# A change to a kernel

A Trainium2 kernel in raw Bass. Each change is traced through the code before it is run; then its result is given, and at the end why.

## The inputs

From the reference program:

~~~python
D_MODEL = 1024
BATCH = 1
SEQ = 1024
DEPTH = 1
MEM_LEN = 256
HEAD_DIM = 64
SWA_HEADS = 8
SWA_KV_HEADS = 2
WINDOW = 128
BLOCK = 128
N_BUCKETS = 32
MAX_DISTANCE = 128
GLA_HEADS = 4
GLA_DK = 32
GLA_DV = 64
GLA_RANK = 16
GLA_TAU = 16.0
GLA_CHUNK = 32
MEM_HEADS = 4
D_FF = 2816
EPS = 1e-6
SWA_Q_W = SWA_HEADS * HEAD_DIM
SWA_KV_W = SWA_KV_HEADS * HEAD_DIM
GLA_QK_W = GLA_HEADS * GLA_DK
GLA_V_W = GLA_HEADS * GLA_DV
MEM_Q_W = MEM_HEADS * HEAD_DIM
MIX_W = SWA_Q_W + GLA_V_W + MEM_Q_W
IN_SIZES = (SWA_Q_W, SWA_KV_W, SWA_KV_W, GLA_QK_W, GLA_QK_W, GLA_V_W, GLA_V_W, GLA_RANK, MEM_Q_W)
IN_W = SWA_Q_W + 2 * SWA_KV_W + 2 * GLA_QK_W + 2 * GLA_V_W + GLA_RANK + MEM_Q_W
kernel_name = "hymba_swa_sink_gla_memxattn_macaron"
_drawn_inputs = setup_inputs
def setup_inputs(seed: int = 0) -> dict:
    key = jax.random.key(seed)
    ks = jax.random.split(key, 24)
    L, D = DEPTH, D_MODEL
    return {
        "x": _normal(ks[0], (BATCH, SEQ, D), 1.0),
        "mem": _normal(ks[1], (BATCH, MEM_LEN, D), 1.0),
        "ffn1_norm": _gain(ks[2], (L, D)),
        "ffn1_w_gate": _normal(ks[3], (L, D, D_FF), D ** -0.5),
        "ffn1_w_up": _normal(ks[4], (L, D, D_FF), D ** -0.5),
        "ffn1_w_down": _normal(ks[5], (L, D_FF, D), D_FF ** -0.5),
        "mix_norm": _gain(ks[6], (L, D)),
        "mem_norm": _gain(ks[7], (L, D)),
        "w_in": _normal(ks[8], (L, D, IN_W), D ** -0.5),
        "w_mem_kv": _normal(ks[9], (L, D, 2 * MEM_Q_W), D ** -0.5),
        "swa_q_norm": _gain(ks[10], (L, HEAD_DIM)),
        "swa_k_norm": _gain(ks[11], (L, HEAD_DIM)),
        "swa_sinks": _normal(ks[12], (L, SWA_HEADS), 0.5),
        "rel_bias": _normal(ks[13], (N_BUCKETS, SWA_HEADS), 0.2),
        "gla_w_gate_up": _normal(ks[14], (L, GLA_RANK, GLA_QK_W), GLA_RANK ** -0.5),
        "gla_b_gate": _normal(ks[15], (L, GLA_QK_W), 0.01),
        "gla_out_norm": _gain(ks[16], (L, GLA_DV)),
        "mem_q_norm": _gain(ks[17], (L, HEAD_DIM)),
        "mem_k_norm": _gain(ks[18], (L, HEAD_DIM)),
        "w_out": _normal(ks[19], (L, MIX_W, D), MIX_W ** -0.5),
        "ffn2_norm": _gain(ks[20], (L, D)),
        "ffn2_w_gate": _normal(ks[21], (L, D, D_FF), D ** -0.5),
        "ffn2_w_up": _normal(ks[22], (L, D, D_FF), D ** -0.5),
        "ffn2_w_down": _normal(ks[23], (L, D_FF, D), D_FF ** -0.5),
    }
def setup_inputs(seed=0):
    import zlib
    import numpy as np
    out = dict(_drawn_inputs(seed))
    spreads = {}
    factors = {'mem_norm': 8.0,
     'swa_q_norm': 8.0,
     'swa_k_norm': 8.0,
     'swa_sinks': 64.0,
     'rel_bias': 13.095,
     'gla_b_gate': 43.909,
     'gla_out_norm': 11.306,
     'mem_q_norm': 8.0,
     'mem_k_norm': 8.0,
     'ffn2_norm': 3.103}
    for name, (base, spread) in spreads.items():
        noise = np.random.default_rng([zlib.crc32(name.encode()), seed]).standard_normal(out[name].shape)
        drawn = base * np.exp(spread * noise) if base else spread * noise
        out[name] = __import__('jax').numpy.asarray(drawn.astype(out[name].dtype))
    for name, factor in factors.items():
        out[name] = (out[name] * factor).astype(out[name].dtype)
    return out
~~~

## The kernel

This version passes the check below. Parts that the changes do not touch are left out, as marked.

~~~python
from contextlib import ExitStack
import itertools
import numpy as np
import concourse.bass as bass
from concourse import mybir
F32 = mybir.dt.float32
F32R = mybir.dt.float32r
U8 = mybir.dt.uint8
ALU = mybir.AluOpType
ACT = mybir.ActivationFunctionType
AX = mybir.AxisListType
P = 128
# ... lines 13 to 15 left out
HALF = 512
# ... lines 17 to 20 left out
KB = 1024
# ... lines 22 to 41 left out
HEAD_GROUPS = 4 * len(HEAD_PARTS) // 2
DOWN_STEPS = PAIRS * len(DOWN_PRODUCTS)
PROJ = ["v", "gv0", "gv1", "glr", "gk", "gq", "mv0", "mv1", "mk0", "mk1", "k",
        "q0", "q1", "q2", "q3", "mq0", "mq1", "gg0", "gg1"]
def split_product(nc, out, w_hi, w_lo, x_hi, x_lo, first, last, resumed=False):
    nc.tensor.matmul(out, w_hi, x_hi, start=first, stop=False, skip_group_check=resumed)
    nc.tensor.matmul(out, w_hi, x_lo, start=False, stop=False, skip_group_check=resumed)
    return nc.tensor.matmul(out, w_lo, x_hi, start=False, stop=last, skip_group_check=resumed)
def build(nc, x_in, mem_in, w_gate1, w_up1, w_down1, w_proj, w_mem, w_out, w_gate2, w_up2, w_down2, gains_in,
          mem_gain_in, head_gains_in, sinks_in, rel_bias_in, bucket_of_in, gate_up_in, gate_bias_in,
          masks_in, ident_in, head_ones_in, out):
    ctx = ExitStack()
    with ctx:
        sb = lambda name, shape, dt=F32: ctx.enter_context(nc.sbuf_tensor(name, shape, dt))
        sem = lambda name: ctx.enter_context(nc.semaphore(name))
        def phase(*tensors):
            with ExitStack() as stack:
# ... lines 59 to 65 stand in the diff
        head_gains = sb("head_gains", [P, 5])
        sinks = sb("sinks", [P, SWA_HEADS])
        gate_bias = sb("gate_bias", [P, P])
        head_of = sb("head_of", [P, GLA_HEADS])
        diag_of = sb("diag_of", [P, NB, GLA_HEADS])
        gate_up_w = sb("gate_up_w", [GLA_RANK, P])
        masks = sb("masks", [P, SPLITS, HEAD], U8)
        rstd_tok = sb("rstd_tok", [P, KT + 2])
        places = itertools.count()
        def place(at, *tensors):
            skip = [(f"skip{next(places)}", [P, at // 4], F32)] if at else []
            return phase(*skip, *tensors)[len(skip):]
        xT, hT_hi, hT_lo = place(0, ("xT", [P, KT, T], F32), ("hT_hi", [P, KT, T], F32R), ("hT_lo", [P, KT, T], F32R))
        qg, kg = zip(*[place((48 + 32 * i) * KB, (f"qg{i}", [P, SPLITS, P], F32), (f"kg{i}", [P, SPLITS, P], F32))
                       for i in range(2)])
        state_heads = place(55 * KB, ("state_heads", [P, GLA_HEADS, GLA_DV], F32))[0]
        tanh_of = place(87 * KB, ("tanh_of", [P, 2, P], F32))[0]
        kg_first = place(196 * KB, ("kg_first", [P, SPLITS, P], F32))[0]
        glu, rstd = place(196 * KB, ("glu", [P, NHALF, HALF], F32), ("rstd", [P, T], F32))
# ... lines 85 to 87 left out
        x_dram = nc.dram_tensor("x_dram", (D, T), F32, kind="Internal").ap()
        his, los, raws = ({}, {}), ({}, {}), ({}, {})
        for f, order in enumerate((PARTS, PARTS[4::-1] + PARTS[5:])):
            for c, r in enumerate(order):
                his[f][r], los[f][r] = place((32 + 16 * c) * KB, (f"hi{r}_{f}", [P, KK, HALF], F32R),
                                             (f"lo{r}_{f}", [P, KK, HALF], F32R))
                raws[f][r] = place((40 + 16 * c) * KB, (f"raw{r}_{f}", [P, KK, HALF], F32))[0]
            los[f]["B22"] = place(24 * KB, (f"loB22_head{f}", [P, KK, HALF], F32R))[0]
            his[f]["B12"], los[f]["B12"] = his[f][("T4", "T2")[f]], his[f]["T3"]
        raws[1]["T1"] = place(112 * KB, ("rawT1_first", [P, KK, HALF], F32))[0]
        ring8 = place(196 * KB, ("ring8", [P, 2, HALF], F32R))[0]
        ring, w_raw = place(144 * KB, ("ring", [P, RING, 2, HALF], F32R), ("w_raw", [P, 2, 4, HALF], F32))
        ring_raw = place(144 * KB, ("ring_raw", [P, RING, 2, HALF], F32))[0]
        down_raw = place(144 * KB, ("down_raw", [P, DOWN_RING, 2, HALF], F32))[0]
        down_ring = place(144 * KB, ("down_ring", [P, DOWN_RING, 2, HALF], F32R))[0]
        wd = [dict(zip(("11", "21", "22", "12"), place(32 * KB, *[(f"wd{q}", [P, PAIRS, HALF], F32)
                                                                  for q in ("11", "21", "22", "12")]))),
              dict(zip(("22", "21", "11"), place(46 * KB, *[(f"wd{q}_mirrored", [P, PAIRS, HALF], F32)
                                                            for q in ("22", "21", "11")])))]
        wd12_mirrored = (place(32 * KB, ("wd12_low", [P, 7, HALF], F32))[0],
                         place(112 * KB, ("wd12_high", [P, PAIRS - 7, HALF], F32))[0])
        G11, U11, act11 = place(188 * KB, ("G11", [P, HALF], F32), ("U11", [P, HALF], F32), ("act11", [P, HALF], F32))
        (G12, U12, G22, U22, G21, act22, act21, act12, actT1, actT2, actT3, actT4) = place(0, *[
            (n, [P, HALF], F32) for n in ("G12", "U12", "G22", "U22", "G21", "act22", "act21", "act12",
                                          "actT1", "actT2", "actT3", "actT4")])
        squares = {0: place(128 * KB, ("squares0", [P, KT, HALF], F32))[0],
                   1: place(80 * KB, ("squares1", [P, KT, HALF], F32))[0]}
        rel_bias, bucket_of = place(188 * KB, ("rel_bias", [N_BUCKETS + 1, SWA_HEADS], F32),
                                    ("bucket_of", [N_BUCKETS + 1, ROW], F32))
        bias_row = place(194 * KB, ("bias_row", [SWA_HEADS, ROW], F32))[0]
        masks_f, spans_raw = place(120 * KB, ("masks_f", [P, LEVELS, P], F32), ("spans_raw", [P, LEVELS, P], F32))
        memT, memT_hi, memT_lo = place(96 * KB, ("memT", [P, KT, MEM], F32), ("memT_hi", [P, KT, MEM], F32R),
                                       ("memT_lo", [P, KT, MEM], F32R))
        qT, mqT = place(96 * KB, ("qT", [P, 4, T], F32), ("mqT", [P, 2, T], F32))
        kT, mkT, mv, vg, gqk, log_a, ggT = place(
            144 * KB, ("kT", [P, T], F32), ("mkT", [P, 2, MEM], F32), ("mv", [P, 2, 2 * P], F32),
            ("vg", [P, NB, 3 * P], F32), ("gqk", [P, 2, T], F32), ("log_a", [P, NB, P], F32), ("ggT", [P, 2, T], F32))
        p_hi, p_lo = place(120 * KB, ("p_hi", [P, 3, D], F32R), ("p_lo", [P, 3, D], F32R))
        p_raw = place(184 * KB, ("p_raw", [P, 3, D], F32))[0]
        (PT1, spans, Pg1, A_T0, A_T1, decays, edges, k_hat_tok, state, span_end, chunk_decay, row_max, shift, sink_shift,
         sink_exp, row_sum, row_inv) = place(
            120 * KB,
            ("PT1", [P, 2, HALF], F32), ("spans", [P, SPLITS + 1, P], F32), ("Pg1", [P, 4, 2 * P], F32),
            ("A_T0", [P, GLA_HEADS, P], F32), ("A_T1", [P, GLA_HEADS, P], F32),
            ("decays", [P, SPLITS + 2, P], F32), ("edges", [P, 2, 2, P], F32), ("k_hat_tok", [P, P], F32),
            ("state", [P, GLA_DV], F32), ("span_end", [P, NB], F32), ("chunk_decay", [P, NB], F32),
# ... lines 134 to 139 stand in the diff
        ps = ctx.enter_context(nc.psum_tensor("ps", [P, 8, HALF], F32))
        BANK_X, BANK_Y, BANK_BIAS, BANK_WARM, BANK_NORM = (0, 2), (1, 3), 4, 5, 6
        WARM = 10
        DOWN_X, DOWN_Y = 4, 0
        NPROJ = len(PROJ)
        MEM_UNITS = ["mk0", "mk1", "mv0", "mv1"]
        X_UNITS = [n for n in PROJ if n not in MEM_UNITS]
        gains_scaled, masks_ready = sem("gains_scaled"), sem("masks_ready")
        mem_landed, bias_stored, bias_landed = sem("mem_landed"), sem("bias_stored"), sem("bias_landed")
        gains_landed, rel_bias_landed = sem("gains_landed"), sem("rel_bias_landed")
        bias_row_summed, bias_row_ready = sem("bias_row_summed"), sem("bias_row_ready")
        p_landed = [sem(f"p_landed{i}") for i in range(3)]
# ... lines 152 to 162 stand in the diff
            "scored probs_ready inverted scaled turned pt_ready values_done shifted sums_ready").split()]
        (biased, swa_hi_ready, swa_lo_ready, mem_y_hi_ready, mem_y_lo_ready, spans_landed, span_summed, decay_ready, q_gated,
         k_gated, edge_ready, diag_set, level_ready, level_taken, k_hat_turned, k_hat_copied, kv_ready, state_ready,
         state_spread, o_ready, o_copied) = [sem(n) for n in (
            "biased swa_hi_ready swa_lo_ready mem_y_hi_ready mem_y_lo_ready spans_landed span_summed decay_ready q_gated "
            "k_gated edge_ready diag_set level_ready level_taken k_hat_turned k_hat_copied kv_ready state_ready "
            "state_spread o_ready o_copied").split()]
        const_landed = sem("const_landed")
        const_set = sem("const_set")
        x_landed = [sem(f"x_landed{i}") for i in range(8)]
# ... lines 173 to 179 stand in the diff
        squared = sem("squared")
        sumsq_added = sem("sumsq_added")
        norm_summed = sem("norm_summed")
        norm_rooted = sem("norm_rooted")
        rstd_ready = sem("rstd_ready")
        masks_landed, span_built, spans_stored = sem("masks_landed"), sem("span_built"), sem("spans_stored")
        x_squared, x_scaled, x_normed = [sem(n) for n in "x_squared x_scaled x_normed".split()]
        part_added = {n: sem(f"part_added{n}") for n in ("T1", "T2", "T3", "T4")}
        part_hi, part_ready = sem("part_hi"), sem("part_ready")
        w_landed = [{q: sem(f"w_landed{x}_{q}") for q in ("11", "12", "21", "22")} for x in range(2)]
        w_summed, op_hi, op_ready = sem("w_summed"), sem("op_hi"), sem("op_ready")
        wd_summed = {n: sem(f"wd_summed{n}") for n in ("S1", "S2", "S3", "S4")}
        prod_done, copied, added, silued, acted, act_t = [sem(n) for n in "prod_done copied added silued acted act_t".split()]
        act_stored = {r: sem(f"act_stored{r}") for r in PARTS}
        wd_landed = {q: [sem(f"wd_landed{q}_{c}") for c in range(3)] for q in ("11", "12", "21", "22")}
        b_landed = [sem(f"b_landed{i}") for i in range(DOWN_RING // 2)]
        xr_landed = [sem(f"xr_landed{i}") for i in range(4)]
        step_done, tile_done, down_added = sem("step_done"), sem("tile_done"), sem("down_added")
# ... lines 198 to 205 left out
        def wait(eng, s, value):
            if isinstance(value, int) and value <= 0:
                return
            eng.wait_ge(s, value)
# ... lines 210 to 254 left out
        def prep_scale(dve, f, m):
            x_in_place(dve, f, 0, m)
            nc.vector.tensor_scalar(scaled_x(f, m, 0), part(xT, m, 0), gains[:, 2 * f, m:m + 1], None, ALU.mult
# ... lines 258 to 260 left out
        def prep_norm(dve, f, h, m):
# ... lines 262 to 264 left out
            if f == 0 and h == 0 and m < KK:
                dve.wait_ge(x_scaled, m + 1)
                ins = nc.vector.tensor_tensor(at, at, by, ALU.mult)
            else:
                x_in_place(dve, f, h, m)
                ins = nc.vector.scalar_tensor_tensor(out=at, in0=part(xT, m, h), scalar=gains[:, 2 * f, m:m + 1], in1=by,
                                                     op0=ALU.mult, op1=ALU.mult)
            ins.then_inc(x_normed, 1)
        def sum_t1(dve, f, j):
            dve.wait_ge(x_normed, x_normed_count(f, 1, j))
            nc.vector.tensor_tensor(part_raw(f, "T2", j), part_raw(f, "T3", j), part_raw(f, "T1", j), ALU.subtract
                                    ).then_inc(part_added["T1"], 1)
        def sum_t3(dve, f, j):
# ... lines 278 to 280 left out
            nc.vector.tensor_tensor(part_raw(f, "T3", j), part_raw(f, "B22", j), part_raw(f, "T3", j), ALU.subtract
                                    ).then_inc(part_added["T3"], 1)
        def sum_t2(dve, f, j):
# ... lines 284 to 286 left out
            nc.vector.tensor_tensor(part_raw(f, "B22", j), part_raw(f, "B22", j), part_raw(f, "T2", j), ALU.subtract
                                    ).then_inc(part_added["T2"], 1)
        def sum_t4(dve, f, j):
            dve.wait_ge(part_added["T2"], f * KK + j + 1)
            nc.vector.tensor_tensor(part_raw(f, "T4", j), part_raw(f, "T4", j), part_raw(f, "B22", j), ALU.subtract
# ... lines 292 to 294 left out
        def split_hi(act, f, r, j):
# ... lines 296 to 301 left out
            nc.scalar.activation(part_hi_of(f, r, j), part_source(f, r, j), ACT.Copy).then_inc(part_hi, 1)
        def split_lo(dve, f, r, j):
# ... lines 304 to 310 left out
            nc.vector.tensor_tensor(part_lo_of(f, r, j), part_source(f, r, j), part_hi_of(f, r, j).bitcast(F32), ALU.subtract
# ... lines 312 to 314 left out
        def head_op_hi(act, f, u):
# ... lines 316 to 319 left out
            nc.scalar.activation(unit_slot(u)[:, 0, :], w_of(x, q), ACT.Copy).then_inc(op_hi, 1)
        def head_op_lo(dve, f, u):
            q, x = UNITS[u]
            dve.wait_ge(op_hi, Base(f).head_op + u + 1)
            nc.vector.tensor_tensor(unit_slot(u)[:, 1, :], w_of(x, q), unit_slot(u)[:, 0, :].bitcast(F32), ALU.subtract
# ... lines 325 to 368 left out
        def head_gated(dve, f, h, a, at, out_):
# ... lines 370 to 375 left out
            nc.vector.tensor_tensor(out_[:], ps[:, pair_bank(h, a, 1), :], at[:], ALU.mult).then_inc(acted, 1)
# ... lines 377 to 398 left out
        def split_op_hi(act, f, i, e):
# ... lines 400 to 407 left out
            nc.scalar.activation(ring[:, e % RING, 0, :], op_source(e), ACT.Copy).then_inc(op_hi, 1)
        def split_op_lo(dve, f, i, e):
            b = Base(f)
            wait(dve, op_hi, b.op + OPS * i + e + 1)
            nc.vector.tensor_tensor(ring[:, e % RING, 1, :], op_source(e), ring[:, e % RING, 0, :].bitcast(F32),
                                    ALU.subtract).then_inc(op_ready, 1)
# ... lines 414 to 418 left out
        def w_sums_early(pool, f, i):
            b = Base(f)
            for x in range(2):
                wait(pool, w_landed[x]["21"], 16 * (b.pair + i + 1))
                wait(pool, op_ready, b.op + OPS * i + x + 1)
                nc.gpsimd.tensor_tensor(w_of(x, "11"), w_of(x, "11"), w_of(x, "21"), ALU.subtract).then_inc(w_summed, 1)
# ... lines 425 to 429 left out
        def w_sums_s2(pool, f, i):
            b = Base(f)
            for x in range(2):
                wait(pool, w_summed, b.w_sum + 8 * i + 3 + x)
                nc.gpsimd.tensor_tensor(w_of(x, "21"), w_of(x, "22"), w_of(x, "11"), ALU.subtract).then_inc(w_summed, 1)
        def w_sums_s4(pool, f, i):
            b = Base(f)
            for x in range(2):
                wait(pool, w_summed, b.w_sum + 8 * i + 5 + x)
                wait(pool, op_ready, b.op + OPS * i + 2 + x + 1)
                nc.gpsimd.tensor_tensor(w_of(x, "12"), w_of(x, "12"), w_of(x, "21"), ALU.subtract).then_inc(w_summed, 1)
        def act_sums(pool, f, i):
            n = Base(f).pair + i
            for c, (name, out_, a, b_) in enumerate((("T1", actT1, act12, act11), ("T2", actT2, act22, actT1),
# ... lines 444 to 450 left out
                nc.gpsimd.tensor_tensor(out_[:], a[:], b_[:], ALU.subtract).then_inc(act_t, 1)
# ... lines 452 to 504 left out
        def ffn_scalar(act, f):
            b = Base(f)
            def copy_x(i, x, done, dst, free):
# ... lines 508 to 512 left out
                nc.scalar.activation(dst[:], ps[:, BANK_X[x], :], ACT.Copy).then_inc(copied, 1)
# ... lines 514 to 589 left out
        def ffn_vector(dve, f):
# ... lines 591 to 596 left out
            def gated(i, out_, u, g, n_added, n_silu, name, n_t):
# ... lines 598 to 604 left out
                nc.vector.tensor_tensor(out_[:], u, g[:], ALU.mult).then_inc(acted, 1)
# ... lines 606 to 721 left out
        def down_op_hi(act, f, k):
# ... lines 723 to 730 left out
            nc.scalar.activation(down_ring[:, down_slot(k), 0, :], down_source(f, k), ACT.Copy).then_inc(op_hi, 1)
        def down_op_lo(dve, f, k):
            dve.wait_ge(op_hi, Base(f).down_op + k + 1)
            nc.vector.tensor_tensor(down_ring[:, down_slot(k), 1, :], down_source(f, k),
                                    down_ring[:, down_slot(k), 0, :].bitcast(F32), ALU.subtract).then_inc(op_ready, 1)
        def down_s3(dve, f, j):
            dve.wait_ge(wd_landed["21"][piece(j)], wd_count(f, piece(j)))
            dve.wait_ge(op_ready, Base(f).down_op + 2 * j + 1)
            nc.vector.tensor_tensor(wd_tile(f, "11", j), wd_tile(f, "11", j), wd_tile(f, "21", j), ALU.subtract
                                    ).then_inc(wd_summed["S3"], 1)
        def down_s24(dve, f, j):
# ... lines 742 to 746 left out
            nc.vector.tensor_tensor(raw, wd_tile(f, "22", j), wd_tile(f, "11", j), ALU.subtract).then_inc(wd_summed["S2"], 1)
            dve.wait_ge(wd_summed["S2"], Base(f).wd_sum + j + 1)
            dve.wait_ge(op_ready, Base(f).down_op + 2 * (PAIRS + j) + 1)
            nc.vector.tensor_tensor(wd_tile(f, "12", j), wd_tile(f, "12", j), raw, ALU.subtract).then_inc(wd_summed["S4"], 1)
# ... lines 751 to 761 left out
        def down_add(dve, f, p, n, mh, h, bank, j):
# ... lines 763 to 773 left out
            nc.vector.scalar_tensor_tensor(out=dst, in0=ps[:, bank + j, :], scalar=0.5, in1=dst,
                                           op0=ALU.mult, op1=ALU.add).then_inc(down_added, 1)
# ... lines 776 to 857 left out
        def load_x(sp, f, mh, h):
            src = (x_in, x_dram)[f].rearrange("(m p) t -> p m t", p=P)
            sp.dma_start(xT[:, 4 * mh:4 * mh + 4, h * HALF:(h + 1) * HALF],
                         src[:, 4 * mh:4 * mh + 4, h * HALF:(h + 1) * HALF]).then_inc(xr_landed[2 * mh + h], 16)
# ... lines 862 to 897 left out
        def spans_pool(pool):
# ... lines 899 to 905 left out
            for l in range(SPLITS):
                c = P >> (l + 1)
                mid = lower(at, l)[:, :, c - 1:c].to_broadcast([P, HEAD // c, c])
                nc.gpsimd.tensor_tensor(upper(spans_raw[:, l, :], l), upper(at, l), mid, ALU.subtract).then_inc(span_built, 1)
                nc.gpsimd.tensor_tensor(lower(spans_raw[:, l, :], l), mid, lower(at, l), ALU.subtract).then_inc(span_built, 1)
# ... lines 911 to 946 left out
        def norm_hi(act, n, m, h):
# ... lines 948 to 950 left out
            nc.scalar.activation(part(hT_hi, m, h), part(xT, m, h), ACT.Copy,
# ... lines 952 to 963 left out
        def norm_square(act, n, m, h):
# ... lines 965 to 976 left out
            nc.scalar.activation(glu[:, c % 2, :], part(xT, m, h), ACT.Square).then_inc(squared, 1)
        def norm_vector(dve, n, m, h):
            dve.wait_ge(h_hi_ready, split_count(n, m, h))
            dve.wait_ge(op_ready, Base(0).down_op + 2 * 6 * PAIRS)
            nc.vector.scalar_tensor_tensor(out=part(hT_lo, m, h), in0=part(xT, m, h), scalar=gains[:, n, m:m + 1],
                                           in1=part(hT_hi, m, h).bitcast(F32), op0=ALU.mult,
                                           op1=ALU.subtract).then_inc(h_ready, 1)
        def norm_pool(pool, n):
            started = set()
            for m, h in square_steps(n):
# ... lines 987 to 993 left out
                if h not in started:
                    started.add(h)
                    nc.gpsimd.tensor_scalar(acc, glu[:, c % 2, :], 1.0, 1.0, ALU.mult, ALU.mult).then_inc(sumsq_added, 1)
# ... lines 997 to 999 left out
        def unit_sync(sp, u):
            wait(sp, p_ready, u - 2)
            n = PROJ[u] if u < NPROJ else None
            if n is None:
                src = w_out[(u - NPROJ) * P:(u - NPROJ + 1) * P, :]
            elif n in MEM_UNITS:
                i = MEM_UNITS.index(n)
                src = w_mem[i * P:(i + 1) * P, :]
            else:
                i = X_UNITS.index(n)
                src = w_proj[i * P:(i + 1) * P, :]
            sp.dma_start(p_raw[:, u % 3, :], src).then_inc(p_landed[u % 3], 16)
        def unit_free(u):
            return last_group[u - 3] if u >= 3 else 0
        def unit_scalar(act, u):
# ... lines 1015 to 1026 left out
            nc.scalar.activation(p_hi[:, s, :], p_raw[:, s, :], ACT.Copy).then_inc(p_hi_ready, 1)
        def unit_vector(dve, u, engine=None):
# ... lines 1029 to 1035 left out
            (engine or nc.vector).tensor_tensor(p_lo[:, s, :], p_raw[:, s, :], p_hi[:, s, :].bitcast(F32),
                                    ALU.subtract).then_inc(p_ready, 1)
# ... lines 1038 to 1062 left out
                                             for h in range(NHALF)]
        def normed_at(i):
            n, h = normed[i]
            cols = slice(h * HALF, (h + 1) * HALF)
            if n[:2] == "mk":
                return mkT[:, int(n[2]), :], head_gains[:, 3:4]
            if n[:2] == "mq":
                return mqT[:, int(n[2]), cols], head_gains[:, 2:3]
            if n[0] == "q":
                return qT[:, int(n[1]), cols], head_gains[:, 0:1]
            return kT[:, cols], head_gains[:, 1:2]
        def width(i):
            return MEM if normed[i][0][:2] == "mk" else HALF
        GLA_OUT = len(normed)
        def head_buffer(i, w):
            return {GLA_OUT: qT[:, 0, 0:w], GLA_OUT + 1: qT[:, 1, 0:w]}.get(i, glu[:, i % 2, 0:w])
        def head_bank(i, w):
# ... lines 1080 to 1092 stand in the diff
                                 scale=1.0 / HEAD).then_inc(head_rooted, 1)
        def head_norm(dve, i, at, gain, w):
            dve.wait_ge(head_rooted, i + 1)
            bank = head_bank(i, w)
            nc.vector.reciprocal(bank, bank).then_inc(head_inverted, 1)
            dve.wait_ge(head_inverted, i + 1)
            nc.vector.scalar_tensor_tensor(out=at, in0=at, scalar=gain, in1=bank, op0=ALU.mult, op1=ALU.mult
                                           ).then_inc(head_normed, 1)
        DELAY = 2
        def proj_bank(i):
            return i % 4 if i < NG - 2 else 6 + i - (NG - 2)
        def delayed(i):
            if i - DELAY < 0:
                return None
            n, h = groups[i - DELAY]
            if n == "glr":
                return ("gate", h)
# ... lines 1110 to 1112 left out
        def proj_tensor(pe):
            for i, (n, h) in enumerate(groups):
# ... lines 1115 to 1120 left out
                if i == NG - 2:
                    pe.wait_ge(diag_taken, 1)
                if i == NG - 1:
                    spans_of(pe, 0)
                    pe.wait_ge(proj_taken, NG - 2)
                    pe.wait_ge(head_normed, len(normed))
# ... lines 1127 to 1165 left out
                                             ones[:, 0:1], start=(k == 0), stop=(k == KT - 1))
                    for k in range(KT):
                        mm = nc.tensor.matmul(ps[:, 4, 0:MEM], ones[:, :], memT[:, k, :], start=(k == 0),
                                              stop=(k == KT - 1))
                    mm.then_inc(mem_summed, 1)
                small = delayed(i)
                if small and small[0] == "gate":
                    g = small[1]
                    pe.wait_ge(proj_taken, gi[("glr", g)] + 1)
                    pe.wait_ge(mem_normed, 3)
                    for t in range(4):
                        mm = nc.tensor.matmul(ps[:, 4 + g, t * P:(t + 1) * P], glu[0:GLA_RANK, g, t * P:(t + 1) * P],
                                              gate_up_w[:, :], start=True, stop=True)
                    mm.then_inc(gate_ready, 1)
                elif small:
                    j = small[1]
                    if j < 2:
                        pe.wait_ge(gate_summed, 2)
# ... lines 1184 to 1190 stand in the diff
                    mm.then_inc(diag_summed, 1)
        def mem_split_scalar(act):
            act.wait_ge(mem_landed, 16)
            for k in range(KT):
                nc.scalar.activation(memT_hi[:, k, :], memT[:, k, :], ACT.Copy,
                                     scale=mem_gain[:, k:k + 1]).then_inc(mem_hi_ready, 1)
        def mem_split_vector(dve):
            for k in range(KT):
                dve.wait_ge(mem_hi_ready, k + 1)
                nc.vector.scalar_tensor_tensor(out=memT_lo[:, k, :], in0=memT[:, k, :], scalar=mem_gain[:, k:k + 1],
                                               in1=memT_hi[:, k, :].bitcast(F32), op0=ALU.mult,
                                               op1=ALU.subtract).then_inc(mem_lo_ready, 1)
        def proj_scalar(act):
            mem_split_scalar(act)
            act.wait_ge(tok_summed, 1)
            nc.scalar.activation(ps[:, 5, 0:KT], ps[:, 5, 0:KT], ACT.Sqrt, bias=eps[:, 0:1],
                                 scale=1.0 / D).then_inc(mem_rooted, 1)
            norm_root(act, 1)
            act.wait_ge(mem_lo_ready, KT)
            nc.scalar.activation(memT[:], memT[:], ACT.Square).then_inc(mem_split, 3)
            for i, (n, h) in enumerate(groups):
                for u in prefetch.get(i, []):
                    unit_scalar(act, u)
                if i == NB - 1:
                    act.wait_ge(mem_summed, 1)
                    nc.scalar.activation(ps[:, 5, KT:KT + 2], ps[:, 5, KT:KT + 2], ACT.Sqrt, bias=eps[:, 0:1],
                                         scale=1.0 / D).then_inc(mem_rooted, 1)
                    nc.scalar.activation(ps[:, 4, 0:MEM], ps[:, 4, 0:MEM], ACT.Sqrt, bias=eps[:, 0:1],
                                         scale=1.0 / D).then_inc(mem_rooted, 1)
                if (n, h) in normed:
                    j = normed.index((n, h))
                    act.wait_ge(proj_taken, i + 1)
                    if j == 0:
                        act.wait_ge(gate_ready, 2)
                    head_square(act, j, normed_at(j)[0], width(j))
                small = delayed(i)
                if small and small[0] == "gate":
                    g = small[1]
                    bank = ps[:, 4 + g, :]
                    act.wait_ge(gate_min, g + 1)
                    nc.scalar.activation(bank, bank, ACT.Abs).then_inc(gate_log, 1)
                    act.wait_ge(gate_log, 3 * g + 1)
                    nc.scalar.activation(bank, bank, ACT.Exp, scale=-1.0).then_inc(gate_log, 1)
                    act.wait_ge(gate_log, 3 * g + 2)
                    nc.scalar.activation(bank, bank, ACT.Ln, bias=ones[:, 0:1]).then_inc(gate_log, 1)
                elif small:
                    head_root(act, small[1], width(small[1]))
        def proj_vector(dve):
# ... lines 1239 to 1242 left out
            for i, (n, h) in enumerate(groups):
# ... lines 1244 to 1261 left out
                if n == "v":
                    ins = nc.vector.tensor_scalar(vg[:, h, :], bank[:, 0:3 * P], rstd_tok[:, h:h + 1], None, ALU.mult)
                elif n == "mv":
                    ins = nc.vector.tensor_scalar(mv[:, h, :], bank[:, 0:2 * P], rstd_tok[:, KT + h:KT + h + 1], None,
                                                  ALU.mult)
                elif n in ("mk0", "mk1"):
                    ins = nc.vector.tensor_tensor(mkT[:, int(n[2]), :], bank[:, 0:MEM], memT[:, 0, :], ALU.mult)
                elif n == "gq":
                    ins = nc.vector.scalar_tensor_tensor(out=gqk[:, 0, cols], in0=bank, scalar=float(GLA_DK) ** -0.5,
                                                         in1=rstd[:, cols], op0=ALU.mult, op1=ALU.mult)
                elif n == "glr":
                    ins = nc.vector.tensor_tensor(glu[0:GLA_RANK, h, :], bank[0:GLA_RANK, :],
                                                  rstd[0:GLA_RANK, cols], ALU.mult)
                else:
                    at = {"gk": lambda: gqk[:, 1, cols], "k": lambda: kT[:, cols],
                          "g": lambda: ggT[:, int(n[2]), cols], "m": lambda: mqT[:, int(n[2]), cols],
                          "q": lambda: qT[:, int(n[1]), cols]}
                    dst = at[n if n in at else n[0]]()
                    ins = nc.vector.tensor_tensor(dst, bank, rstd[:, cols], ALU.mult)
                ins.then_inc(proj_taken, 1)
                small = delayed(i)
                if small and small[0] == "gate":
# ... lines 1284 to 1287 left out
                    nc.vector.tensor_tensor(of, of, gate_bias[:].unsqueeze(1).to_broadcast([P, 4, P]), ALU.add
                                            ).then_inc(gate_biased, 1)
                    dve.wait_ge(gate_biased, g + 1)
                    nc.vector.tensor_scalar(la, of, 0.0, None, ALU.min).then_inc(gate_min, 1)
                    dve.wait_ge(gate_log, 3 * g + 3)
                    dve.wait_ge(gate_min, g + 1)
                    nc.vector.tensor_tensor(la, la, of, ALU.subtract).then_inc(gate_summed, 1)
                elif small:
                    at, gain = normed_at(small[1])
                    head_norm(dve, small[1], at, gain, width(small[1]))
                if i == gi[("q0", 0)]:
                    dve.wait_ge(diag_summed, 1)
                    nc.vector.tensor_copy(diag_of[:].rearrange("p t h -> p (t h)"), ps[:, 6, 0:NB * GLA_HEADS]
                                          ).then_inc(diag_taken, 1)
# ... lines 1302 to 1338 left out
        def spans_of(pe, n):
            wait(pe, pt_ready, unit_count(0, n - 1))
            if n == 0:
                pe.wait_ge(spans_landed, 16)
                pe.wait_ge(gate_summed, 2)
# ... lines 1344 to 1347 left out
        def bias_max(dve, u, n):
# ... lines 1349 to 1358 left out
            nc.vector.tensor_scalar(shift[:, hs], row_max[:, hs], -1.0, None, ALU.mult).then_inc(shifted, 1)
            own = sinks[:].rearrange("p (g u j) -> p g u j", g=2, u=2)[:, :, u, :]
            two = lambda t: t[:, hs].rearrange("p (g j) -> p g j", g=2)
            nc.vector.tensor_tensor(two(sink_shift), own, two(row_max), ALU.subtract
                                    ).then_inc(shifted, 1)
        def gate_edges(dve, n):
# ... lines 1365 to 1367 left out
            nc.vector.tensor_tensor(edges[:, n % 2, :, :], decays[:, SPLITS:SPLITS + 2, :], gqk[:, :, blk(n)], ALU.mult
# ... lines 1369 to 1376 left out
        def mix_tensor(pe):
# ... lines 1378 to 1399 left out
            def turn(u, n):
# ... lines 1401 to 1407 left out
                for kt in key_tiles(n, u):
                    for i in range(4):
                        tr = nc.tensor.transpose(ps[:, TURN_BANK[u] + kt, i * P:(i + 1) * P],
                                                 P_of[u][:, i, kt * P:(kt + 1) * P], ident[:, :])
                tr.then_inc(turned, 1)
            def turn_k_hat(n):
                pe.wait_ge(edge_ready, n + 1)
                pe.wait_ge(level_taken, SPLITS * (n + 1))
                nc.tensor.transpose(ps[:, VALUE_BANK, 0:P], edges[:, n % 2, 1, :], ident[:, :]).then_inc(k_hat_turned, 1)
# ... lines 1417 to 1457 left out
            for n in range(NB):
# ... lines 1459 to 1468 left out
                else:
                    pe.wait_ge(probs_ready, probs_count(2, n))
                    head_sum(pe, GLA_OUT, HALF)
                    head_sum(pe, GLA_OUT + 1, HALF)
# ... lines 1473 to 1487 left out
        def mix_scalar(act):
            def gate_decays(n):
# ... lines 1490 to 1494 left out
                nc.scalar.activation(total, ps[:, SPAN_BANK + 1, HALF - 1:HALF], ACT.Copy, scale=1.0 / GLA_TAU
# ... lines 1496 to 1520 left out
            def pt_copy(u, n):
# ... lines 1522 to 1530 left out
                nc.scalar.activation(PT[u][:, at, :], ps[:, TURN_BANK[u] + tiles[0]:TURN_BANK[u] + 2, :], ACT.Copy
                                     ).then_inc(pt_ready, 1)
            def k_hat_copy(n):
                act.wait_ge(k_hat_turned, n + 1)
                wait(act, kv_ready, n)
                nc.scalar.activation(k_hat_tok[:], ps[:, VALUE_BANK, 0:P], ACT.Copy).then_inc(k_hat_copied, 1)
            def o_copy(n):
                act.wait_ge(o_ready, n + 1)
                nc.scalar.activation(gqk[:, :, blk(n)], ps[:, O_BANK, 0:2 * P].rearrange("p (j t) -> p j t", j=2), ACT.Copy
                                     ).then_inc(o_copied, 1)
            def out_gate(n):
                wait(act, out_gate_ready, n)
                nc.scalar.activation(tanh_of[:], ggT[:, :, blk(n)], ACT.Tanh, scale=0.5).then_inc(out_gate_tanh, 1)
            def first_square(c):
                act.wait_ge(o_copied, NB // 2)
                act.wait_ge(scored, unit_count(1, NB // 2 - 1))
                head_square(act, GLA_OUT + c, gla_item(c)[2], HALF)
            def swa_hi(n):
                act.wait_ge(values_done, unit_count(1, n))
                nc.scalar.activation(hT_hi[:, 0:4, blk(n)], ps[:, VALUE_BANK, :].rearrange("p (j t) -> p j t", j=4), ACT.Copy
                                     ).then_inc(swa_hi_ready, 1)
            def mem_hi(n):
                act.wait_ge(values_done, unit_count(2, n))
                nc.scalar.activation(hT_hi[:, 6:8, blk(n)], ps[:, O_BANK, 2 * P:4 * P].rearrange("p (j t) -> p j t", j=2),
                                     ACT.Copy).then_inc(mem_y_hi_ready, 1)
            gate_decays(0)
            exps(0, 0)
            for n in range(NB):
# ... lines 1559 to 1565 left out
                else:
                    unit_scalar(act, NPROJ)
                    out_gate(n)
                    for c in range(2):
                        head_root(act, GLA_OUT + c, HALF)
# ... lines 1571 to 1580 left out
        def mix_vector(dve):
# ... lines 1582 to 1590 left out
            def gate_q(n):
                dve.wait_ge(decay_ready, 4 * n + 2)
                wait(dve, level_ready, n - 1)
                nc.vector.tensor_tensor(qg[n % 2][:], decays[:, 0:SPLITS, :],
                                        gqk[:, 0, blk(n)].unsqueeze(1).to_broadcast([P, SPLITS, P]), ALU.mult
# ... lines 1596 to 1609 left out
            def update_state(n):
# ... lines 1611 to 1615 left out
                nc.vector.scalar_tensor_tensor(out=state[:], in0=state[:], scalar=chunk_decay[:, n:n + 1],
                                               in1=ps[:, VALUE_BANK, P:P + GLA_DV], op0=ALU.mult, op1=ALU.add
                                               ).then_inc(state_ready, 1)
            def gate_out(n):
                dve.wait_ge(out_gate_tanh, n + 1)
                nc.vector.scalar_tensor_tensor(out=ggT[:, :, blk(n)], in0=tanh_of[:], scalar=1.0, in1=ggT[:, :, blk(n)],
                                               op0=ALU.add, op1=ALU.mult).then_inc(out_gate_ready, 1)
            def swa_lo(n):
                dve.wait_ge(swa_hi_ready, n + 1)
                nc.vector.tensor_tensor(hT_lo[:, 0:4, blk(n)], ps[:, VALUE_BANK, :].rearrange("p (j t) -> p j t", j=4),
                                        hT_hi[:, 0:4, blk(n)].bitcast(F32), ALU.subtract).then_inc(swa_lo_ready, 1)
            def mem_lo(n):
                dve.wait_ge(mem_y_hi_ready, n + 1)
                nc.vector.tensor_tensor(hT_lo[:, 6:8, blk(n)],
                                        ps[:, O_BANK, 2 * P:4 * P].rearrange("p (j t) -> p j t", j=2),
                                        hT_hi[:, 6:8, blk(n)].bitcast(F32), ALU.subtract).then_inc(mem_y_lo_ready, 1)
# ... lines 1632 to 1659 left out
        def mix_pool(pool):
            def set_diagonal(n):
                wait(pool, o_ready, n - 1)
                nc.gpsimd.tensor_tensor(A_T[n % 2][:], ident[:].unsqueeze(1).to_broadcast([P, GLA_HEADS, P]),
                                        diag_of[:, n, :].unsqueeze(2).to_broadcast([P, GLA_HEADS, P]), ALU.mult
                                        ).then_inc(diag_set, 1)
            def gate_k(n):
                pool.wait_ge(decay_ready, 4 * n + 2)
                wait(pool, level_ready, n - 1)
                nc.gpsimd.tensor_tensor(kg_of(n)[:], decays[:, 0:SPLITS, :],
                                        gqk[:, 1, blk(n)].unsqueeze(1).to_broadcast([P, SPLITS, P]), ALU.mult
                                        ).then_inc(k_gated, 1)
            def scale(u, n):
                pool.wait_ge(inverted, unit_count(u, n))
                at = band(n) if u < 2 else slice(0, MEM)
                for i in range(4):
                    p = P_of[u][:, i, at]
                    nc.gpsimd.tensor_scalar(p, p, row_inv[:, 4 * u + i:4 * u + i + 1], 1.0, ALU.mult, ALU.mult
                                            ).then_inc(scaled, 1)
            def spread_state(n):
                pool.wait_ge(state_ready, n + 1)
                pool.wait_ge(o_ready, n + 1)
                nc.gpsimd.tensor_tensor(state_heads[:], state[:].unsqueeze(1).to_broadcast([P, GLA_HEADS, GLA_DV]),
                                        head_of[:].unsqueeze(2).to_broadcast([P, GLA_HEADS, GLA_DV]), ALU.mult
                                        ).then_inc(state_spread, 1)
            pool.wait_ge(head_summed, len(normed))
# ... lines 1686 to 1689 left out
            pool.wait_ge(diag_taken, 1)
# ... lines 1691 to 1701 left out
        def gla_item(c):
            j, h = c % 2, c // 2
            cols = slice(h * HALF, (h + 1) * HALF)
            return j, cols, gqk[:, j, cols]
        def gla_hi(act, c):
            j, cols, at = gla_item(c)
            act.wait_ge(gla_gated, c + 1)
            nc.scalar.activation(hT_hi[:, 4 + j, cols], at, ACT.Copy).then_inc(gla_hi_ready, 1)
        def gla_norm(dve, c):
            j, cols, at = gla_item(c)
            head_norm(dve, GLA_OUT + c, at, head_gains[:, 4:5], HALF)
            dve.wait_ge(head_normed, GLA_OUT + c + 1)
            dve.wait_ge(out_gate_ready, NB // 2 * (c // 2 + 1))
            nc.vector.tensor_tensor(at, at, ggT[:, j, cols], ALU.mult).then_inc(gla_gated, 1)
        def gla_lo(dve, c):
            j, cols, at = gla_item(c)
            dve.wait_ge(gla_hi_ready, c + 1)
            nc.vector.tensor_tensor(hT_lo[:, 4 + j, cols], at, hT_hi[:, 4 + j, cols].bitcast(F32),
                                    ALU.subtract).then_inc(gla_lo_ready, 1)
        def out_bank(g):
            return (g + 2) % 4
        def out_tensor(pe):
# ... lines 1724 to 1741 left out
            for g in range(4):
                if g in (2, 3):
                    pe.wait_ge(head_normed, GLA_OUT + g - 1)
                product(g, attention)
                if g == 0:
                    pe.wait_ge(pt_ready, unit_count(2, NB - 1))
                    head_sum(pe, GLA_OUT + 2, HALF)
                    head_sum(pe, GLA_OUT + 3, HALF)
# ... lines 1750 to 1759 left out
        def out_scalar(act):
            square = lambda c: head_square(act, GLA_OUT + c, gla_item(c)[2], HALF)
            root = lambda c: head_root(act, GLA_OUT + c, HALF)
# ... lines 1763 to 1837 left out
        def _(sp):
# ... lines 1839 to 1845 left out
            for dst, src in consts:
                sp.dma_start(dst, src).then_inc(const_landed, 16)
# ... lines 1848 to 1872 left out
                        load_w(sp, 1, 1, q, 0)
            sp.wait_ge(p_ready, NPROJ + KT)
            for q in ("21", "22"):
                load_w(sp, 1, 1, q, 0)
            for i in range(2 * KT):
                spill_x(sp, i)
            ffn_sync(sp, 1)
            y_sync(sp)
        @block.gpsimd
        def _(pool):
            nc.gpsimd.memset(eps[:], EPS).then_inc(const_set, 1)
            nc.gpsimd.memset(ones[:], 1.0).then_inc(const_set, 1)
            nc.gpsimd.memset(rel_bias[:], MASKED).then_inc(const_set, 1)
            pool.wait_ge(bias_row_ready, 1)
            pool.dma_start(bias_dram.rearrange("(h p u) -> h p u", h=SWA_HEADS, p=P),
                           bias_row[:].unsqueeze(1).to_broadcast([SWA_HEADS, P, ROW])).then_inc(bias_stored, 16)
            ffn_pool(pool, 0)
# ... lines 1890 to 1896 stand in the diff
            ffn_pool(pool, 1)
        @block.scalar
        def _(act):
            act.dma_start(gains[:], gains_in).then_inc(gains_landed, 16)
            act.wait_ge(const_set, 3)
            act.dma_start(rel_bias[0:N_BUCKETS, :], rel_bias_in).then_inc(rel_bias_landed, 16)
            act.dma_start(bucket_of[:], bucket_of_in).then_inc(rel_bias_landed, 16)
            nc.scalar.activation(rstd_tok[:, 0:1], eps[:], ACT.Sqrt)
            def square(m, h):
                act.wait_ge(x_landed[4 * h + m // 2], 16)
                nc.scalar.activation(squares[h][:, m, :], part(xT, m, h), ACT.Square).then_inc(x_squared, 1)
            def hi(f, r):
                for j in range(KK):
                    split_hi(act, f, r, j)
            def ops(f, *us):
                for u in us:
                    head_op_hi(act, f, u)
# ... lines 1914 to 1939 left out
        def _(dve):
# ... lines 1941 to 1970 left out
            for c, by in ((0, float(HEAD) ** -0.5), (2, float(HEAD) ** -0.5), (4, 0.5)):
                nc.vector.tensor_scalar(head_gains[:, c:c + 1], head_gains[:, c:c + 1], by, None,
                                        ALU.mult).then_inc(gains_scaled, 1)
            nc.vector.tensor_reduce(head_of[:], ident[:].rearrange("p (h d) -> p h d", d=GLA_DK), AX.X, ALU.add
# ... lines 1975 to 2026 left out
def kernel(**inputs):
# ... lines 2028 to 2044 left out
    arrays = {
# ... lines 2046 to 2062 left out
        "ident": np.eye(P, dtype=np.float32),
        "head_ones": np.kron(np.eye(2, dtype=np.float32), np.ones((HEAD, HEAD), np.float32)),
# ... lines 2065 to 2075 left out
~~~

## The check

Each version is built for the chip and then run in the instruction-level simulator with its race detector on. The run must end, and the outputs must be finite and agree with the reference within bounds. A version can fail by a data race, a semaphore race, a deadlock, NaN or inf, wrong values, a read of memory that it has not written, or a refusal by the build. The simulator fills memory that was never written with NaN and refuses most reads of bytes that still belong to an earlier tile. The race detector takes semaphore waits and drains, with what follows from them, as order. Queue order serves between TensorE's matmuls and transposes, except in the row-tile case below; on another engine it does not order a compute instruction's write after an earlier compute instruction's read, whatever the distance. It also counts as data races, when nothing orders them, two engines on one PSUM bank and 32-partition quadrant, reads included; two matmuls from different row tiles of one tiling mode into one bank and quadrant; and two Pool instructions in which different Q7 cores both read or both write the same 16 partitions, the cores being counted from each operand's start partition. A wait on an engine's compute instruction covers its earlier compute instructions. Most reads of SBUF or PSUM bytes last written under another tensor's name are refused, padding included.

## Change 1, to the kernel above

~~~diff
--- before.py
+++ after.py
@@ -59,7 +59,8 @@
                 return [stack.enter_context(nc.sbuf_tensor(name, shape, dt)) for name, shape, dt in tensors]
         ident = sb("ident", [P, P])
         ones = sb("ones", [P, P])
-        head_ones = sb("head_ones", [P, P])
+        head_ones_raw = phase(("head_ones_raw", [P, P], F32))[0]
+        head_ones = sb("head_ones", [P, P], F32R)
         eps = sb("eps", [P, 1])
         gains = sb("gains", [P, 3, KT])
         mem_gain = sb("mem_gain", [P, KT])
@@ -134,6 +135,8 @@
             ("row_max", [P, 8], F32), ("shift", [P, 12], F32), ("sink_shift", [P, 8], F32),
             ("sink_exp", [P, 8], F32), ("row_sum", [P, 12], F32), ("row_inv", [P, 12], F32))
         A_T = (A_T0, A_T1)
+        square_hi = place(180 * KB, ("square_hi", [P, 2, HALF], F32R))[0]
+        square_lo = place(196 * KB, ("square_lo", [P, 2, HALF], F32R))[0]
         bias, Pg0 = place(184 * KB, ("bias", [P, SWA_HEADS, 2 * P], F32), ("Pg0", [P, 4, 2 * P], F32))
         P_of = [Pg0[:], Pg1[:], rstd[:].rearrange("p (h k) -> p h k", h=4)]
         PT = (glu, PT1, glu)
@@ -152,11 +155,11 @@
         p_hi_ready = sem("p_hi_ready")
         p_ready = sem("p_ready")
         (tok_summed, proj_ready, proj_taken, mem_hi_ready, mem_lo_ready, mem_split, mem_summed, mem_rooted, mem_normed, gate_ready,
-         gate_biased, gate_min, gate_log, gate_summed, diag_product, diag_summed, diag_taken, head_squared, head_summed,
+         gate_biased, gate_min, gate_log, gate_summed, pool_product, diag_summed, diag_taken, head_squared, head_summed,
          head_rooted, head_normed, out_gate_tanh, out_gate_ready, out_added, gla_gated, gla_hi_ready, gla_lo_ready, state_cleared,
          head_inverted) = [sem(n) for n in (
             "tok_summed proj_ready proj_taken mem_hi_ready mem_lo_ready mem_split mem_summed mem_rooted mem_normed gate_ready "
-            "gate_biased gate_min gate_log gate_summed diag_product diag_summed diag_taken head_squared head_summed "
+            "gate_biased gate_min gate_log gate_summed pool_product diag_summed diag_taken head_squared head_summed "
             "head_rooted head_normed out_gate_tanh out_gate_ready out_added gla_gated gla_hi_ready gla_lo_ready state_cleared "
             "head_inverted").split()]
         scored, probs_ready, inverted, scaled, turned, pt_ready, values_done, shifted, sums_ready = [sem(n) for n in (
@@ -173,7 +176,7 @@
         consts = [(mem_gain[:], mem_gain_in), (head_gains[:], head_gains_in),
                   (sinks[:], sinks_in.rearrange("(a n) -> a n", a=1).to_broadcast([P, SWA_HEADS])),
                   (gate_bias[:], gate_bias_in.rearrange("n a -> a n").to_broadcast([P, P])), (gate_up_w[:], gate_up_in),
-                  (ident[:], ident_in), (head_ones[:], head_ones_in)]
+                  (ident[:], ident_in), (head_ones_raw[:], head_ones_in)]
         NCONST = len(consts)
         h_hi_ready = sem("h_hi_ready")
         h_ready = sem("h_ready")
@@ -1080,13 +1083,27 @@
             return ps[:, {GLA_OUT: 0, GLA_OUT + 1: 1}.get(i, 4 + i % 2), 0:w]
         def head_square(act, i, src, w):
             wait(act, head_summed, i - 1)
+            if i < GLA_OUT:
+                nc.scalar.activation(square_hi[:, i % 2, 0:w], src, ACT.Square).then_inc(head_squared, 1)
             nc.scalar.activation(head_buffer(i, w), src, ACT.Square).then_inc(head_squared, 1)
+        def squared_count(i):
+            return i + 1 + min(i + 1, GLA_OUT)
+        def head_square_lo(pool, i, w):
+            pool.wait_ge(head_squared, squared_count(i))
+            nc.gpsimd.tensor_tensor(square_lo[:, i % 2, 0:w], head_buffer(i, w), square_hi[:, i % 2, 0:w].bitcast(F32),
+                                    ALU.subtract).then_inc(pool_product, 1)
         def head_sum(pe, i, w):
-            pe.wait_ge(head_squared, i + 1)
-            if i < GLA_OUT:
-                wait(pe, head_normed, i - 1)
-            nc.tensor.matmul(head_bank(i, w), head_ones[:, :], head_buffer(i, w), start=True,
-                             stop=True).then_inc(head_summed, 1)
+            if i >= GLA_OUT:
+                pe.wait_ge(head_squared, squared_count(i))
+                nc.tensor.matmul(head_bank(i, w), head_ones_raw[:, :], head_buffer(i, w), start=True,
+                                 stop=True).then_inc(head_summed, 1)
+                return
+            wait(pe, head_normed, i - 1)
+            pe.wait_ge(head_squared, squared_count(i))
+            nc.tensor.matmul(head_bank(i, w), head_ones[:, :], square_hi[:, i % 2, 0:w], start=True, stop=False)
+            pe.wait_ge(pool_product, i + 2)
+            nc.tensor.matmul(head_bank(i, w), head_ones[:, :], square_lo[:, i % 2, 0:w], start=False, stop=True
+                             ).then_inc(head_summed, 1)
         def head_root(act, i, w):
             act.wait_ge(head_summed, i + 1)
             nc.scalar.activation(head_bank(i, w), head_bank(i, w), ACT.Sqrt, bias=eps[:, 0:1],
@@ -1184,7 +1201,7 @@
                     head_sum(pe, j, width(j))
                 if i == gi[("k", 1)]:
                     pe.wait_ge(gains_scaled, 4)
-                    pe.wait_ge(diag_product, 1)
+                    pe.wait_ge(pool_product, 1)
                     for t in range(NB):
                         mm = nc.tensor.matmul(ps[:, 6, t * GLA_HEADS:(t + 1) * GLA_HEADS], ggT[:, 0, blk(t)], head_of[:, :],
                                               start=True, stop=True)
@@ -1890,7 +1907,9 @@
             spans_pool(pool)
             norm_pool(pool, 1)
             pool.wait_ge(proj_taken, gi[("gq", 1)] + 1)
-            nc.gpsimd.tensor_tensor(ggT[:, 0, :], gqk[:, 0, :], gqk[:, 1, :], ALU.mult).then_inc(diag_product, 1)
+            nc.gpsimd.tensor_tensor(ggT[:, 0, :], gqk[:, 0, :], gqk[:, 1, :], ALU.mult).then_inc(pool_product, 1)
+            for i in range(GLA_OUT):
+                head_square_lo(pool, i, width(i))
             mix_pool(pool)
             norm_pool(pool, 2)
             pool.wait_ge(gla_lo_ready, 4)
~~~

### Trace

1. Hunks in diff order.
 - Allocation: `head_ones_raw` (F32, [P,P]) comes from `phase(...)`; `head_ones` becomes F32R from `sb(...)`.
 - `square_hi` F32R at 180 KB and `square_lo` F32R at 196 KB, each [P,2,512], 4 KB per partition.
 - The semaphore `diag_product` is renamed `pool_product`.
 - `consts`: the DMA destination changes from `head_ones` to `head_ones_raw`.
 - `head_square` adds a write of `square_hi`; `squared_count` and `head_square_lo` are new; `head_sum` splits into two F32R matmuls for i < GLA_OUT and one F32 matmul with `head_ones_raw` otherwise. Banks are 4 and 5, or 0 and 1.
 - The PE wait before the diagonal sums uses `pool_product`.
 - The Pool block gains a loop of `head_square_lo` before `mix_pool`.

2. Counts. `normed` holds mk0 and mk1 (one each), k (2), q0..q3 (8) and mq0, mq1 (4), so GLA_OUT = 16. `squared_count(i) = i + 1 + min(i + 1, 16)`: i=0 gives 2, i=7 gives 16, i=15 gives 32, i=16 gives 33, i=19 gives 36. ACT increments twice for each i < 16 and once afterwards: after i=0 the value is 2, after i=15 it is 32, after i=16 it is 33. The numbers match.

3. `pool_product`. Pool increments it first for the diagonal product (1), then once per i: i=0 gives 2, i=7 gives 9, i=15 gives 17. PE waits `i + 2`: 2, 9, 17. All increments come from Pool, so no foreign increment can meet the wait. The diagonal wait of 1 is met by the first increment.

4. Is there a deadlock at the first trip? Pool reaches the loop after `norm_pool(pool, 1)` and `proj_taken` at gq1. In PROJ, gq stands before mv0, mk0 and mk1, so item 0 comes later than that product. ACT issues both squares without needing Pool. Pool then needs `head_squared` 2, and PE needs `pool_product` 2. ACT for i=2 waits `head_summed` 1, which PE gives after its second matmul of i=0. No cycle appears. At the other end, Pool leaves the loop after i=15; `mix_pool` starts with `head_summed` 16, which PE gives after Pool's last increment.

5. Does `square_lo` damage `glu`? `glu` starts at 196 KB and is [P,2,512] F32, so slot i % 2 of `square_lo` is the same 2 KB as `head_buffer(i)`. The Pool instruction reads `glu` and writes the same addresses elementwise, equal index to equal index. `glu` was last written under its own name by ACT, and PE then reads `square_lo`, written under that name by Pool. ACT's next write to the slot, item i+2, waits `head_summed` i+1, past PE's read of item i and therefore past Pool's. For item 0 the gate inputs in `glu` are protected by `act.wait_ge(gate_ready, 2)`.

6. Does `square_hi` cross `ggT`? From 144 KB: kT 4, mkT 2, mv 2, vg 12, gqk 8, log_a 4, ggT 8, total 40 KB, ending at 184. `ggT[:, 1, :]` therefore holds 180 to 184 KB, the same bytes as `square_hi`. The diagonal product uses only `ggT[:, 0, :]`, at 176 to 180. `ggT[:, 1, :]` is first written by gg1, groups NG-2 and NG-1. Item 15 is mq1 h=1, group NG-5, and its sum is issued at group NG-3, two later. DVE's evacuation of gg1 follows PE's projection matmuls of NG-2, which are in PE's order after both matmuls of item 15, and the second one waits for Pool's read. So the old accesses are covered and DVE rewrites under `ggT`. `p_raw` begins at 184, and no overlap arises there.

7. Operands. The squares are fp32 outputs of ACT and GpSimd in SBUF; Pool touches no PSUM. The two products use F32R for both operands, like `split_product`. `start=True, stop=False` then `start=False, stop=True` in bank 4 + i % 2 form one group of at most 512 columns. The Trainium skill's PSUM page says the first matmul clears the bits over its bank and quadrants and the next adds; PE queue order serves between them. The bank's previous reader is covered by `wait(pe, head_normed, i - 1)`, meaning item i-2 is normed.

8. Who writes `head_ones`? `phase` enters the tensors in `with ExitStack() as stack` and returns them after that stack closes, so the space of `head_ones_raw` is free again. The next allocation, `head_ones = sb("head_ones", [P, P], F32R)`, has the same 512 bytes per partition and takes the same place. The constant load is now `(head_ones_raw[:], head_ones_in)`, written by `sp.dma_start(dst, src)`. No hunk adds an ACT, DVE or Pool instruction with `head_ones` as output, and the only old writer in `consts` was renamed away.

9. Can the alias stand in for the write? Numerically the ones and zeros would be usable in F32R. The check, however, refuses most reads of bytes last written under another tensor's name. At item 0, `nc.tensor.matmul(head_bank(i, w), head_ones[:, :], square_hi[...])` reads `head_ones` bytes whose last writer is the DMA to `head_ones_raw`. Step 5's alias is different: there each read follows a write under the name it reads. If the two addresses did not coincide, `head_ones` would be wholly unwritten, which is again a refused read.

10. Is the raw path itself sound? For i >= 16, `head_ones_raw` is read under the name the DMA wrote; nothing rewrites the bytes. It lies after the failure and does not matter for it.

11. Weighing. The counts, the `glu` alias and the `ggT` alias close. The read of `head_ones` at the first head sum is certain on every schedule, with no writer under that name. A build refusal of an F32R operand loaded as plain F32 is a smaller possibility, since the builder's rule is not among the printed lines. The forecast is that the run stops at the first F32R head sum with a refused read of memory holding another tensor's data.

Verdict before the run: it reads memory that it has not written, or goes out of bounds (chance of passing: 5 in 100).

### Result

The version read memory that it had not written, or went out of bounds.

~~~text
RuntimeError: Attempt to read data for sbuf tensor head_ones (id: 9) accessed memory that's potentially conflicting with
  - head_ones_raw (line 59, 
~~~

## Trying a fix

Step 9 found this fault: the message's `head_ones` (id 9) is its F32R operand, and `head_ones_raw` (line 59) the DMA's name. A rounding copy must write `head_ones`, PE must wait for it, and raw reads must change name. `mem_lo_ready` can count the copy without another semaphore.

~~~diff
--- before.py
+++ after.py
@@ -1096,9 +1096,10 @@
             if i >= GLA_OUT:
                 pe.wait_ge(head_squared, squared_count(i))
-                nc.tensor.matmul(head_bank(i, w), head_ones_raw[:, :], head_buffer(i, w), start=True,
+                nc.tensor.matmul(head_bank(i, w), head_ones[:, :].bitcast(F32), head_buffer(i, w), start=True,
                                  stop=True).then_inc(head_summed, 1)
                 return
             wait(pe, head_normed, i - 1)
             pe.wait_ge(head_squared, squared_count(i))
+            pe.wait_ge(mem_lo_ready, KT + 1)
             nc.tensor.matmul(head_bank(i, w), head_ones[:, :], square_hi[:, i % 2, 0:w], start=True, stop=False)
             pe.wait_ge(pool_product, i + 2)
@@ -1213,4 +1214,5 @@
                                      scale=mem_gain[:, k:k + 1]).then_inc(mem_hi_ready, 1)
         def mem_split_vector(dve):
+            dve.wait_ge(const_landed, 16 * NCONST)
             for k in range(KT):
                 dve.wait_ge(mem_hi_ready, k + 1)
@@ -1218,4 +1220,5 @@
                                                in1=memT_hi[:, k, :].bitcast(F32), op0=ALU.mult,
                                                op1=ALU.subtract).then_inc(mem_lo_ready, 1)
+            nc.vector.tensor_copy(head_ones[:], head_ones_raw[:]).then_inc(mem_lo_ready, 1)
         def proj_scalar(act):
             mem_split_scalar(act)
~~~

DVE's copy writes the landed constant under `head_ones`, and PE waits for increment KT + 1 before its first head sum. ACT's wait for KT stays safe, since DVE's extra increment follows the counted ones. Items 16 to 19 read the same name as F32, with 0 and 1 exact. No space or semaphore is added. The risks are the left-out call of `mem_split_vector`, very likely on DVE before item 0, and a hidden user of the bytes at 180 KB. Chance of passing: 82 in 100.

The patched version passed the check.

The run confirms that the missing write under `head_ones` was the fault and supports the order given by KT + 1 = 9; the patched version was not run on a chip. The patch cures the fault that the check reports and keeps both F32R products; no other printed place needs mending. Its copy puts 0 and 1, exact in F32R, back onto the same bytes, so on a chip it likely changes no value. The call of `mem_split_vector` was a guess at left-out lines, as the forecast says. The wait on `const_landed` there is likely redundant: DVE scales `head_gains`, another entry of `consts`. No run tested it alone.

## Why change 1 failed

The deciding rule is the checker's: most reads of bytes last written under another tensor's name are refused. Before the change `consts` loaded `head_ones` itself, so the DMA wrote the name that the sums read.

The first printed reader is item 0's sum, so it is likely the refused read; the message does not name the instruction.

On a chip (not run) the failing version would find 0 and 1 from the DMA at that address, so likely only the checker objects.

The trace in hindsight. The forecast was right. Steps 8 and 9 decided it. Step 7 is false in "The squares are fp32 outputs of ACT and GpSimd": `square_hi` and `square_lo` are declared F32R, and only `head_buffer` is F32. The recounted values hold: `squared_count` 2, 32 and 33 for items 0, 15 and 16, `pool_product` 2 to 17, and `ggT` at 176 to 184 KB. The first result settles the coincidence of the two addresses and step 11's doubt about a build refusal, since the run reached a read. The pass of the patched version, which leaves those counts and places alone, supports steps 2 to 6 in the simulator.

To carry over. When a constant's load is moved to a new raw tensor, whether or not the old name shares its bytes, look for the instruction that writes the old name before its first read. If such a write shares the raw bytes, check every later read of the raw name as well.
